# A change to a kernel

A Trainium2 kernel in raw Bass. Each change is traced through the code before it is run; then its result is given, and at the end why.

## The inputs

From the reference program:

~~~python
D_MODEL = 1024
BATCH = 1
SEQ = 256
DEPTH = 2
GRID_W = 64
HEAD_DIM = 64
NA_HEADS = (D_MODEL // 2) // HEAD_DIM
GQA_Q_HEADS = (D_MODEL // 2) // HEAD_DIM
GQA_KV_HEADS = GQA_Q_HEADS // 4
NA_KH_MAX = 8
NA_KW = 16
ROPE_THETA = 10000.0
Q_BLOCK = 128
NA_WIDTH = NA_HEADS * HEAD_DIM
GQA_WIDTH = GQA_Q_HEADS * HEAD_DIM
KV_WIDTH = GQA_KV_HEADS * HEAD_DIM
MIX_WIDTH = NA_WIDTH + GQA_WIDTH
IN_SPLITS = [NA_WIDTH, NA_WIDTH, NA_WIDTH, GQA_WIDTH, KV_WIDTH, KV_WIDTH]
IN_WIDTH = sum(IN_SPLITS)
IN_SPLIT_POINTS = [int(p) for p in np.cumsum(IN_SPLITS)[:-1]]
MEM_LEN = 256
MEM_HEADS = 4
MEM_HEAD_DIM = 128
MEM_WIDTH = MEM_HEADS * MEM_HEAD_DIM
D_FF = ((8 * D_MODEL // 3 + 127) // 128) * 128
CONV_W = 3
EPS = 1e-6
NEG_INF = -1e30
SSD_HEADS = 16
SSD_HEAD_DIM = 64
SSD_WIDTH = SSD_HEADS * SSD_HEAD_DIM
SSD_GROUPS = 4
SSD_STATE = 128
CONV_K = 4
SSD_CHUNK = 128
CONV_DIM = SSD_WIDTH + 2 * SSD_GROUPS * SSD_STATE
ATT_HEADS = 16
ATT_HEAD_DIM = 64
BAND_BLOCK = 128
def setup_inputs(seed=0):
    out = dict(first_inputs(seed))
    for name, value in second_inputs(seed + 1).items():
        if name != "x":
            out[name + "_2"] = value
    return out
def setup_inputs(seed=0):
    import zlib
    import numpy as np
    out = dict(_drawn_inputs(seed))
    spreads = {}
    factors = {'norm_mix': 4.271,
     'gqa_q_norm': 8.0,
     'gqa_k_norm': 8.0,
     'norm_mem_q': 8.0,
     'norm_mem_kv': 7.56,
     'ffn1_norm_2': 4.058,
     'd_skip_2': 37.256,
     'ssd_norm_2': 12.816,
     'q_norm_2': 22.08,
     'k_norm_2': 77.141,
     'ffn2_norm_2': 5.913,
     'conv_b_2': 3.253,
     'dt_bias_2': 2.711,
     'a_log_2': 3.3}
    for name, (base, spread) in spreads.items():
        noise = np.random.default_rng([zlib.crc32(name.encode()), seed]).standard_normal(out[name].shape)
        drawn = base * np.exp(spread * noise) if base else spread * noise
        out[name] = __import__('jax').numpy.asarray(drawn.astype(out[name].dtype))
    for name, factor in factors.items():
        out[name] = (out[name] * factor).astype(out[name].dtype)
    return out
~~~

## The kernel

This version passes the check below. Parts that the changes do not touch are left out, as marked.

~~~python
from contextlib import ExitStack
import numpy as np
import concourse.bass as bass
from concourse import mybir
F32 = mybir.dt.float32
FR = mybir.dt.float32r
I32 = mybir.dt.int32
ALU = mybir.AluOpType
ACT = mybir.ActivationFunctionType
AX = mybir.AxisListType
DEPTH = 2
S = 256
KD = 8
FF = 22
EPS = 1e-6
RAWS = 5
HS = 4
AHEAD = 3
NEG = -1e30
C_ID, C_GAIN, C_COS, C_SIN, C_GR, C_KS, C_LC, C_CA, C_BL, C_ONE, C_HD = 0, 128, 160, 288, 416, 672, 800, 1184, 1568, 1570, 1572
C_N = 1588
P_MIX, P_MQ, P_MKV, P_FFN, P_CW, P_CB, P_QN, P_KN = 0, 8, 16, 24, 32, 164, 208, 209
# ... lines 23 to 30 left out
class Signal:
    def __init__(self, name, step=1):
        self.name, self.step = name, step
        self.sem, self.n, self.at = None, 0, {}
# ... lines 35 to 37 left out
    def then_inc(self, sig, *keys):
        sig.n += sig.step
        for k in keys:
            sig.at[k] = sig.n
        if self.ins is not None:
            self.ins.then_inc(sig.sem, sig.step)
class Queue:
    def __init__(self, eng=None):
        self.eng, self.reached = eng, {}
        self.half = 0
    def wait_ge(self, sig, key=None):
        if self.eng is None:
            return
        v = sig.n if key is None else sig.at[key]
        if v > self.reached.get(sig.name, 0):
            self.reached[sig.name] = v
            self.eng.wait_ge(sig.sem, v)
    def dma(self, dst, src):
        return Issued(self.eng and self.eng.dma_start(dst, src))
    def mm(self, o, l, r, first, last, share=False):
        return Issued(self.eng and self.eng.matmul(o, l, r, start=first, stop=last, skip_group_check=share))
    def turn(self, o, i, ident):
        return Issued(self.eng and self.eng.transpose(o, i, ident))
    def act(self, f, o, i, scale=1.0, bias=0.0, acc=None):
        if self.eng is None:
            return Issued(None)
        if f is ACT.Copy:
            return Issued(self.eng.activation(o, i, f, scale=scale))
        if acc is None:
            return Issued(self.eng.activation(o, i, f, bias=bias, scale=scale))
        return Issued(self.eng.activation(o, i, f, bias=bias, scale=scale, accum_out=acc))
    def tt(self, o, a, b, op):
        return Issued(self.eng and self.eng.tensor_tensor(o, a, b, op))
# ... lines 71 to 76 left out
    def stt(self, o, a, s, b, o0, o1):
        return Issued(self.eng and self.eng.scalar_tensor_tensor(out=o, in0=a, scalar=s, in1=b, op0=o0, op1=o1))
# ... lines 79 to 82 left out
    def total(self, o, i):
        return Issued(self.eng and self.eng.tensor_reduce(o, i, AX.X, ALU.add))
# ... lines 85 to 88 left out
class Steps:
    def __init__(self, gen, rate=0.0):
        self.gen, self.rate, self.owed = gen, rate, 0.0
    def beat(self, rate=None):
        self.owed += self.rate if rate is None else rate
        while self.owed >= 0.999:
            self.owed -= 1
            next(self.gen, None)
    def rest(self):
        for _ in self.gen:
            pass
def build(nc, x, mem, wts, wdt, bias, par, cst, gf, out):
    with ExitStack() as ctx:
# ... lines 102 to 111 stand in the diff
        TMP = sb("TMP", [128, 5144])
        SQ = sb("SQ", [128, 4, 256])
        SS = sb("SS", [128, 16])
        M = sb("M", [128, 12288])
        CST = sb("CST", [128, C_N])
        PAR = sb("PAR", [128, P_N])
        RB = sb("RB", [128, S])
        SM = sb("SM", [128, 1024])
        WD = sb("WD", [128, 128])
        WDHL = sb("WDHL", [128, 256], FR)
        WDH, WDL = WDHL[:, 0:128], WDHL[:, 128:256]
        CUM = WDHL[0:48, :]
        HEAD = sb("HEAD", [48, 16], FR)
        PS = [ctx.enter_context(nc.psum_tensor(f"PS{i}", [128, 512], F32)) for i in range(8)]
        signals = []
        def signal(name, step=1):
            signals.append(Signal(name, step))
# ... lines 129 to 137 left out
        hi, ahi, squared, aout, exped, ready = (
            signal(n) for n in ("hi", "ahi", "squared", "aout", "exped", "ready"))
        lo, alo, xnew, dout, small, added, made = (
# ... lines 141 to 144 left out
        BANK, HALF = {}, {}
        SIDES = [(HH, HL, 0), (GH, GL, 14)]
        WHOLE = tuple(range(7))
# ... lines 148 to 150 left out
        def col(a):
            return CST[:, C_GAIN + a:C_GAIN + a + 1] if a < P_CW else PAR[:, a:a + 1]
# ... lines 153 to 155 left out
        def bank(key):
            return PS[BANK[key]]
        def H(side, k):
            h, _, o = SIDES[side]
            return h[:, o + k, :]
        def Lw(side, k):
            _, l, o = SIDES[side]
# ... lines 163 to 199 left out
        def conv_t(i):
            return TMP[:, i % 8 * 520:i % 8 * 520 + 520]
# ... lines 202 to 220 left out
        NA_RATES = [3, 3, 3] + [1, 1, 0] * 3 + [1, 1, 1]
        NA_PARTS = [3, 3, 3] + [1, 1, 1] + [1, 2, 1] * 2 + [1, 1, 1]
        GQA_RATES = [1, 1, 0] * 5
        MEM_RATES = [2, 2, 2, 1, 1, 0, 1, 1, 2]
        DIL_RATES = [1, 1, 1] + [1, 1, 0] * 3 + [0, 1, 0] * 5
        PREP_RATES = [0, 0, 0] + [0, 1, 0] + [1, 1, 0] + [0, 0, 0] + [1, 0, 0] * 5
        DIL_PARTS = [0, 0, 0] + [2, 2, 1] + [1, 1, 0] * 2 + [0, 1, 0] * 5
        def place(j):
            return j if j < 4 else j + 8 if j < 8 else j - 4
        SSD_RATE = 1.5
        def hidden_at(b):
# ... lines 232 to 238 stand in the diff
            return [p for p in range(FF) if TAPPED[2 * p + u] == n - lag]
        GF = M[:, 0:1024]
        MEMT = TMP[:, 0:2048].rearrange("p (t d) -> p t d", t=2)
        RX, RX2, RM = smc(480, 2), smc(482, 2), smc(484, 2)
        R1, FG = smc(486, 4), smc(1004, 8)
        SCQ = SM[:, 540:560].rearrange("p (t n) -> p t n", t=2)
        SCN, SCM = smc(560, 2), smc(562, 2)
        SCL = SM[:, 580:644].rearrange("p (t n) -> p t n", t=2)
        QC, QS = (SM[:, o:o + 128].rearrange("p (t d) -> p t d", t=2) for o in (660, 788))
        KC = SM[:, 208:528].rearrange("p (t d) -> p t d", t=2)[:, :, 0:64]
# ... lines 249 to 255 left out
        MEMX = M[:, 4096:6144].rearrange("p (k s) -> p k s", k=KD)
        BIAS = M[:, 0:4096].rearrange("p (h k) -> p h k", h=8)
# ... lines 258 to 274 left out
        def na_heads(L):
            hs = []
            for h in range(8):
                p0, m = 64 * (h % 2), h // 2
                hs.append(dict(q=[NQ[p0:p0 + 64, m, t * 128:t * 128 + 128] for t in range(2)],
                               k=[NK[p0:p0 + 64, m, :]] * 2, scale=[SCN[:, t:t + 1] for t in range(2)],
                               bias=BIAS[:, h, :], v=[V1[:, t, h * 64:h * 64 + 64] for t in range(2)], dst=m,
# ... lines 282 to 284 left out
        def gqa_heads(L):
            hs = []
            for h in range(8):
                g, m = h % 2, h // 2
                p0 = 64 * g
                hs.append(dict(q=[GQ[p0:p0 + 64, m, t * 128:t * 128 + 128] for t in range(2)],
                               k=[GK[p0:p0 + 64, :]] * 2,
                               scale=[SCQ[:, t, 2 * m + g:2 * m + g + 1] for t in range(2)], bias=None,
# ... lines 293 to 296 left out
        def mem_heads(L):
            hs = []
            for h in range(4):
                hs.append(dict(q=[MQ[:, h, t * 128:t * 128 + 128] for t in range(2)], k=[MK[:, h, :]] * 2,
                               scale=[SCM[:, t:t + 1] for t in range(2)], bias=None,
# ... lines 302 to 305 left out
        def dil_heads(L):
            hs = []
            for h in range(16):
                p0, m = 64 * (h % 2), h // 2
                hs.append(dict(q=[Q2[p0:p0 + 64, m, t * 128:t * 128 + 128] for t in range(2)],
                               k=[K2[p0:p0 + 64, m, 0:128], K2[p0:p0 + 64, m, :]],
                               scale=[SCL[:, t, 2 * place(m) + h % 2:2 * place(m) + h % 2 + 1] for t in range(2)],
                               bias=cc(C_LC, 384),
# ... lines 314 to 321 left out
        def pe_program(e):
            holds, order, at = {}, list(range(8)), [0]
            def take(key, allowed):
                b = next(x for x in order if x in allowed)
                order.remove(b)
                order.append(b)
                old = holds.get(b)
                for by in (aout, dout, alo, xnew, made):
                    if old in by.at:
                        e.wait_ge(by, old)
                holds[b], BANK[key] = key, b
                return PS[b]
            def low_of(key):
                return glo if key[0] == "g" else alo
# ... lines 336 to 352 left out
            def tm_wide(key, acts, ncol, allowed=WHOLE):
                ps = [take((key, t), allowed)[:, 0:ncol] for t in range(2)]
                for i, (ah, al, made_by) in enumerate(acts):
                    h, o = at[0] // 8, at[0] % 8 * 128
                    e.wait_ge(lo, h)
                    e.wait_ge(low_of(made_by), made_by)
                    wh, wl = WH[:, h % HS, o:o + ncol], WL[:, h % HS, o:o + ncol]
                    last = i == len(acts) - 1
                    at[0] += ncol // 128
                    for t in range(2):
# ... lines 363 to 365 left out
                        done = [(key, t)] if last else []
                        if t == 1 and at[0] % 8 == 0:
                            done.append(("half", h))
                        if done:
                            m.then_inc(tile, *done)
                    HALF[key] = HALF[key, i] = h
                    yield
            def fm_four(keys, acts, st, by, allowed=WHOLE):
                ps = [take(k, allowed)[:, 0:S] for k in keys]
                HALF[keys[0], 0] = at[0] // 8
                for part in range(2):
                    for n in range(4):
                        if part == 0 and n == (3 if st and st[0] in ("mq", "ffn") else 2) and st is not None:
                            turn_x(st, 1, by)
                        for i in range(4 * part, 4 * part + 4):
                            ah, al, made_by = acts[i]
                            h, o = at[0] // 8, at[0] % 8 * 128
                            e.wait_ge(lo, "first" if at[0] < 4 else h)
                            e.wait_ge(low_of(made_by), made_by)
                            wh, wl = WH[:, h % HS, o:o + 128], WL[:, h % HS, o:o + 128]
# ... lines 386 to 389 left out
                            done = [keys[n]] if i == 7 else []
                            if at[0] % 8 == 0:
                                done.append(("half", h))
                            if done:
                                m.then_inc(tile, *done)
                        HALF[keys[n]] = h
            def fm_tile(key, acts, allowed=WHOLE):
                ps = take(key, allowed)[:, 0:S]
                for i, (ah, al, made_by) in enumerate(acts):
                    h, o = at[0] // 8, at[0] % 8 * 128
                    e.wait_ge(lo, h)
                    e.wait_ge(low_of(made_by), made_by)
                    wh, wl = WH[:, h % HS, o:o + 128], WL[:, h % HS, o:o + 128]
                    last = i == len(acts) - 1
                    e.mm(ps, wh, ah, i == 0, False)
                    e.mm(ps, wh, al, False, False)
                    m = e.mm(ps, wl, ah, False, last)
                    at[0] += 1
                    done = [key] if last else []
                    if at[0] % 8 == 0:
                        done.append(("half", h))
# ... lines 411 to 416 stand in the diff
                ps = take(key, allowed)
                for t in range(2):
                    m = e.mm(ps[:, t * 128:t * 128 + 128], cols[t], ident, True, True)
                m.then_inc(spread, key)
            def rms_over(st, allowed=WHOLE):
                e.wait_ge(small, ("rx", st))
                put_over(("rb", st), [RX[:, t:t + 1].to_broadcast([128, 128]) for t in range(2)], allowed)
            def residual(name, acts, st=None, allowed=WHOLE, late=None, first=None):
                for c in range(2):
                    for i, _ in enumerate(tm_wide((name, c), acts, 512, allowed if c or first is None else first)):
                        if c == 1 and st is not None and i == turn_at(len(acts)):
                            turn_x(st, 0, lambda c, t: (xnew, (name, c, t)), allowed)
# ... lines 429 to 431 left out
            def run(gen):
                for _ in gen:
                    pass
            def attention(a, heads, widths, fill, rates, two=True, prep=None):
# ... lines 436 to 458 left out
                def weigh(i):
# ... lines 460 to 464 left out
                    for j in (2 * i, 2 * i + 1):
                        e.wait_ge(aout, heads[j]["v_by"])
                        e.wait_ge(aout, (a, "t", j))
# ... lines 468 to 493 left out
            def block1(L):
# ... lines 495 to 554 left out
                def onward():
                    acts = [(GH[:, m, :], GL[:, m, :], (("na", L), m)) for m in range(4)]
                    yield from residual(("wo1", L), acts, allowed=WT + STB)
                    acts = [(GH[:, m, :], GL[:, m, :], (("gqa", L), m)) for m in range(4, 8)]
# ... lines 559 to 564 left out
                fm_four([("mq", L, m) for m in range(4)], mq, ("mq", L), lambda c, t: (xnew, (("wo2", L), c, t)),
                        WHOLE + STB)
                def values():
                    yield from tm_wide(("mv", L), mkv, 512, WT)
                    acts = [(GH[:, m, :], GL[:, m, :], (("mem", L), m)) for m in range(2)]
                    yield from residual(("mo1", L), acts, allowed=WT)
                fill = Steps(values())
                run(attention(("mem", L), mem_heads(L), [256, 256], fill, MEM_RATES, two=False))
                fill.rest()
                acts = [(GH[:, m, :], GL[:, m, :], (("mem", L), m)) for m in range(2, 4)]
                run(residual(("mo2", L), acts, ("ffn", L), WHOLE + STB))
                ffn, whole = acts_of(("ffn", L), 0), acts_of(("wffn", L), 1)
                fm_four([("up", L, n) for n in range(4)], ffn, ("ffn", L), lambda c, t: (xnew, (("mo2", L), c, t)),
                        WHOLE + STB)
                free = tuple(b for b in WHOLE + STB if b not in [BANK["up", L, n] for n in range(4)])
                turn_even(("wffn", L), 0, free)
                rms_over(("ffn", L), free)
                fm_tile(("up", L, 4), ffn, free)
# ... lines 583 to 589 stand in the diff
                acts = acts_of((f, L), side)
                def turn_hidden(b):
                    for m in range(4 * b, min(4 * b + 4, FF), 2):
                        ps = take((f, L, "ht", m // 2), WHOLE)
                        for i in range(4):
                            t, c = i % 2, m % 4 + i // 2
                            e.wait_ge(dout, ((f, L, "u", b), t))
                            x = e.turn(ps[:, i * 128:i * 128 + 128], hid_t(b, t)[:, c * 128:c * 128 + 128], ident)
                        x.then_inc(turned, (f, L, "ht", m // 2))
                for b in range(6):
                    ncol = 512 if b < 5 else 256
                    for i, _ in enumerate(tm_wide((f, L, "g", b), acts, ncol)):
# ... lines 602 to 605 left out
                    run(tm_wide((f, L, "u", b), acts, ncol))
                acts = [(*G(side, m), (f, L, "g", m)) for m in range(FF)]
                run(residual((f, L, "down"), acts, st, late={8: lambda: turn_hidden(5)}))
            def block2(L):
# ... lines 610 to 614 left out
                mix, whole = acts_of(("mix2", L), side), acts_of(("wmix2", L), 1 - side)
                def turn_qk(b, q, allowed):
# ... lines 617 to 619 left out
                    else:
                        e.wait_ge(aout, ("qk", L, b))
# ... lines 622 to 625 left out
                def dt_raw():
                    ps = take(("dt", L), (6, 7))
                    e.wait_ge(made, ("wdl", L))
                    for k, (ah, al, _) in enumerate(mix):
                        wh, wl = WDH[:, k * 16:k * 16 + 16], WDL[:, k * 16:k * 16 + 16]
# ... lines 631 to 635 left out
                def dt_turn():
                    ps = take(("dtt", L), (6, 7))
                    e.wait_ge(aout, ("dt", L))
# ... lines 639 to 677 left out
                def others():
# ... lines 679 to 682 left out
                    acts = [(GH[:, m, :], GL[:, m, :], (("dil", L), m)) for m in range(8)]
                    yield from residual(("wa", L), acts, allowed=WT + STB)
                def prepared():
# ... lines 686 to 694 left out
                    for g in range(4):
# ... lines 696 to 698 left out
                        e.mm(ps[:, 256:384], XC[:, 8 + g, 128:256], XC[:, 12 + g, 128:256], True, True).then_inc(
# ... lines 700 to 711 left out
                def decay(h):
# ... lines 713 to 715 left out
                    e.mm(ps[:, 0:256], HEAD[:, h:h + 1].to_broadcast([48, 128]), CUM, True, True).then_inc(
# ... lines 717 to 767 left out
                acts = [(GH[:, 8 + m, :], GL[:, 8 + m, :], ("yk", L, m)) for m in range(8)]
# ... lines 769 to 775 left out
        def act_program(e):
# ... lines 777 to 779 left out
            def highs_to(n):
                while e.half <= n:
                    h = e.half
                    e.wait_ge(raw[h % RAWS], h)
                    if h >= HS:
                        e.wait_ge(tile, ("half", h - HS))
                    e.act(ACT.Copy, WH[:, h % HS, :], RAW[:, h % RAWS, :]).then_inc(hi, h)
                    e.half += 1
            def high_x(st, k, gain, side):
                e.wait_ge(turned, ("xt", st, k // 2))
                e.act(ACT.Copy, H(side, k), bank(("xt", st, k // 2))[:, k % 2 * 256:k % 2 * 256 + 256],
                      scale=gain).then_inc(ahi, (st, k))
# ... lines 792 to 836 left out
            def values_out(key, dst, c0, rx_by):
                e.wait_ge(small, rx_by)
                for t in range(2):
# ... lines 840 to 843 left out
                    else:
                        i.then_inc(aout, (key, 1), key)
            def attention(a, heads, widths, fill, rates, two=True, prep=None):
                n, rate = len(heads) // 2, iter(rates)
                tot = 512 if widths[0] == 256 else 384
                def exps(j):
# ... lines 850 to 856 left out
                    for t in range(2):
                        sl = keys_of(widths, t)
                        m = e.act(ACT.Exp, exp_t(a, j)[:, sl], src[:, sl], scale=1.0 if biased else h["scale"][t],
                                  bias=nm[:, t:t + 1], acc=den[:, t:t + 1])
# ... lines 861 to 864 left out
                    else:
                        m.then_inc(aout, (a, "s", j), (a, "e", j))
                def probs(j):
# ... lines 868 to 870 left out
                    e.act(ACT.Copy, prob_t(j)[:, 0:tot], bank((a, "t", j))[:, 0:tot]).then_inc(aout, (a, "t", j))
                def high(i):
                    e.wait_ge(weighed, (a, i))
                    if two:
                        d = heads[2 * i]["dst"]
                        e.act(ACT.Copy, GH[:, d, :], bank((a, "o", i))[:, 0:256]).then_inc(ahi, (a, d))
                        return
                    for j in (2 * i, 2 * i + 1):
                        d = heads[j]["dst"]
                        e.act(ACT.Copy, GH[:, d, :], bank((a, "o", j))[:, 0:256]).then_inc(ahi, (a, d))
# ... lines 881 to 906 left out
            def block1(L):
                side = 1 if L else 0
                pb = L * P1
                if L == 0:
                    for k in range(4):
                        high_x(("mix", 0), k, col(P_MIX + k), 0)
                        if k == 1:
                            e.wait_ge(first_in, 0)
                            e.act(ACT.Copy, WH[:, 0, 0:512], RAW[:, 0, 0:512]).then_inc(hi, "first")
                    e.wait_ge(raw[0], 0)
                    e.act(ACT.Copy, WH[:, 0, 512:1024], RAW[:, 0, 512:1024]).then_inc(hi, 0)
# ... lines 918 to 937 left out
                if L == 0:
                    for k in range(0, KD, 2):
                        e.wait_ge(turned, ("memt", k // 2))
                        e.act(ACT.Copy, MEMX[:, k:k + 2, :].rearrange("p k s -> p (k s)"),
                              bank(("memt", k // 2))[:, :]).then_inc(aout, ("memt", k // 2))
                e.wait_ge(par_in, 0)
                def keys_out():
                    for t in range(2):
# ... lines 946 to 949 left out
                        if t == 0:
                            i.then_inc(aout, key)
                        else:
                            i.then_inc(aout, key, ("gkv", L))
# ... lines 954 to 958 left out
                def memory_key(m):
                    key = ("mk", L, m)
                    e.wait_ge(tile, key)
                    e.act(ACT.Copy, MK[:, m, :], bank(key)[:, 0:S]).then_inc(aout, key)
                def rotated_queries(q):
                    key = ("gqt", L, q)
                    e.wait_ge(turned, key)
                    e.act(ACT.Copy, GQ[:, 2 * q:2 * q + 2, :].rearrange("p m s -> p (m s)"),
                          bank(key)[:, :]).then_inc(aout, key)
                def rotated_keys():
                    key = ("gkt", L)
                    e.wait_ge(turned, key)
                    e.act(ACT.Copy, GK, bank(key)[:, 0:S]).then_inc(aout, key)
                def memory(k):
                    e.act(ACT.Copy, H(1 - side, k), MEMX[:, k, :], scale=col(pb + P_MKV + k)).then_inc(
                        ahi, (("mkv", L), k))
                def others():
# ... lines 976 to 983 left out
                    e.wait_ge(aout)
# ... lines 985 to 1029 left out
                def values():
# ... lines 1031 to 1035 left out
                    for t in range(2):
                        e.wait_ge(tile, (("mv", L), t))
                        i = e.act(ACT.Copy, MV[:, t, :], bank((("mv", L), t))[:, :])
                        if t == 0:
                            i.then_inc(aout, (("mv", L), 0))
                        else:
                            i.then_inc(aout, (("mv", L), 1), ("mv", L))
                    highs((("mv", L), KD - 1))
# ... lines 1044 to 1047 left out
                fill.rest()
                run(residual(("mo2", L), 2, ("ffn", L), lambda k: col(pb + P_FFN + k), 0))
                rest_of_x(("ffn", L), lambda k: col(pb + P_FFN + k), 0, ("up", L, 0))
                def identity(n):
                    ch = n % 2 * FF + n // 2
                    key = ("up", L, n)
                    w = col(pb + P_CW + 44 + ch)
                    if n >= 8:
                        e.wait_ge(glo, ("g", L, (n - 8) // 2))
                    if n < 6:
                        e.wait_ge(dout, key)
# ... lines 1059 to 1067 stand in the diff
                    e.act(ACT.Silu, c, c).then_inc(ready, ("silu", L, 2 * p))
                def high(p):
                    e.wait_ge(made, ("gv", L, p))
                    e.act(ACT.Copy, G(1, p)[0], conv_c(2 * p + 1)).then_inc(ahi, ("g", L, p))
                highs(("up", L, 0))
                e.wait_ge(small, ("rx", ("ffn", L)))
                for c in range(2):
# ... lines 1075 to 1081 stand in the diff
                        for k in range(2 * n - 2, 2 * n + 2):
                            high_x(("wffn", L), k, col(pb + P_FFN + k), 1)
                    for p in pair_at(n, 1, 2):
                        high(p)
                    for d in taps_at(n + 1):
# ... lines 1087 to 1092 stand in the diff
                    run(residual(("down", L), FF, ("f1", 0), lambda k: FG[:, k:k + 1], 1, gained=True))
            def conv_c(n):
                return conv_t(n)[:, 260:516]
            def swiglu(f, L, side, gain, then=(), final=False):
                def hidden(b):
                    for m in range(4 * b, min(4 * b + 4, FF), 2):
                        e.wait_ge(turned, (f, L, "ht", m // 2))
                        e.act(ACT.Copy, G2(side, m)[0], bank((f, L, "ht", m // 2))[:, :]).then_inc(
                            ahi, (f, L, "g", m), (f, L, "g", m + 1))
                for b in range(6):
                    ncol = 512 if b < 5 else 256
                    for i in range(KD):
# ... lines 1105 to 1112 left out
                    for i in range(KD):
                        highs(((f, L, "u", b), i))
                        if i == 0:
                            if b == 0:
                                e.wait_ge(small, ("rx", (f, L)))
                            for t in range(2):
# ... lines 1119 to 1122 left out
                                e.act(ACT.Silu, gate_t(t)[:, 0:ncol], bank(key)[:, 0:ncol],
                                      scale=RX[:, t:t + 1]).then_inc(aout, key)
                run(residual((f, L, "down"), FF, *then, late={9: lambda: hidden(5)}))
            def block2(L):
                side = 0 if L else 1
                pb = DEPTH * P1 + L * P2
# ... lines 1129 to 1135 left out
                e.act(ACT.Copy, WDH[:, :], WD[:, :]).then_inc(ready, ("wdh", L))
                def raw_out(b):
                    for t in range(2):
# ... lines 1139 to 1144 left out
                        if t == 0:
                            i.then_inc(aout, key)
                        else:
                            i.then_inc(aout, key, ("qk", L, b))
                def features(b, q):
# ... lines 1150 to 1153 left out
                    e.act(ACT.Copy, dst, bank(key)[:, :], scale=col(pb + (Q_KN if b in (1, 2) else Q_QN))).then_inc(
                        aout, key)
                def band(m):
                    key = ("xbc", L, m)
                    e.wait_ge(tile, key)
                    e.act(ACT.Identity, band_t(m), bank(key)[:, 0:S], scale=col(pb + Q_CW + m + 48),
                          bias=col(pb + Q_CB + m)).then_inc(ready, ("band", L, m))
# ... lines 1161 to 1177 left out
                for n in range(16):
# ... lines 1179 to 1183 left out
                    if n == 2:
                        e.wait_ge(ssd, ("dt", L))
                        e.act(ACT.Copy, SQ[0:16, 3, :], bank(("dt", L))[0:16, 0:S]).then_inc(aout, ("dt", L))
                    if n == 5:
                        e.wait_ge(small, ("ab", L))
                        e.act(ACT.Exp, U_, AB_, scale=-1.0).then_inc(ready, ("u", L))
                        e.act(ACT.Exp, EA, PAR[:, pb + Q_AL:pb + Q_AL + 16]).then_inc(ready, ("ea", L))
# ... lines 1191 to 1200 left out
                def z_tanh(m):
# ... lines 1202 to 1205 left out
                    e.act(ACT.Tanh, band_t(m), bank(key)[:, 0:S], scale=0.5).then_inc(ready, ("zt", L, m))
# ... lines 1207 to 1232 left out
                def decay(h):
                    e.wait_ge(made, ("seg", L, h))
                    tb, ab = dec_t(h), bank(("dec", L, h))
                    e.act(ACT.Exp, tb[:, 128:256], ab[:, 128:256], bias=L0[:, h:h + 1]).then_inc(aout, ("dec", L, h))
# ... lines 1237 to 1243 left out
                def yk_high(m):
                    e.wait_ge(made, ("yn", L, m))
                    e.act(ACT.Copy, GH[:, 8 + m, :], yn_t(m)).then_inc(ahi, ("yk", L, m))
# ... lines 1247 to 1282 left out
        def dve_program(e):
            def lows(key):
                lows_to(min(HALF[key] + AHEAD, 2 * UNITS - 1))
            def lows_to(n):
                while e.half <= n:
                    h = e.half
                    e.wait_ge(hi, h)
                    e.tt(WL[:, h % HS, :], RAW[:, h % RAWS, :],
                         WH[:, h % HS, :].bitcast(F32), ALU.subtract).then_inc(lo, h)
# ... lines 1292 to 1300 left out
            def newton(n):
# ... lines 1302 to 1305 left out
                e.ts(y.bitcast(I32), t.bitcast(I32), -1.0, 1597463007.0, ALU.mult, ALU.add).then_inc(small)
# ... lines 1307 to 1371 left out
            def settle(c, t):
                xs = X[:, t, c * 512:c * 512 + 512]
# ... lines 1374 to 1381 left out
            def residual(name, n, st=None, gain=None, side=0, gained=False, scaled=False, late=None, behind=False):
                def update(c):
                    for t in range(2):
                        key = ((name, c), t)
                        xs = X[:, t, c * 512:c * 512 + 512]
# ... lines 1387 to 1410 left out
            def attention(a, heads, widths, fill, rates, two=True, prep=None):
# ... lines 1412 to 1418 left out
                def maxima(j):
# ... lines 1420 to 1442 left out
                    if h["bias"] is None:
                        e.wait_ge(small)
                        for t in range(2):
                            e.tt(nm[:, t:t + 1], nm[:, t:t + 1], h["scale"][t], ALU.mult).then_inc(
                                small, (a, "max", j))
                def inverse(j):
# ... lines 1449 to 1451 left out
                    else:
                        e.wait_ge(aout, (a, "e", j))
# ... lines 1454 to 1471 left out
            def block1(L):
                side = 1 if L else 0
                pb = L * P1
                def gain(k):
                    return col(pb + P_MIX + k)
                if L == 0:
                    for k in range(4):
                        low_x(("mix", 0), k, gain(k), 0)
                        if k in (1, 3):
                            o = k // 2 * 512
                            e.wait_ge(hi, 0 if o else "first")
                            e.tt(WL[:, 0, o:o + 512], RAW[:, 0, o:o + 512], WH[:, 0, o:o + 512].bitcast(F32),
                                 ALU.subtract).then_inc(lo, 0 if o else "first")
# ... lines 1485 to 1503 left out
                def key_tile(m):
                    key = ("nk", L, m)
                    e.wait_ge(tile, key)
                    e.tt(NK[:, m, :], bank(key)[:, 0:S], RB[:, :], ALU.mult).then_inc(dout, key)
# ... lines 1508 to 1525 left out
                def rotate_keys():
                    e.wait_ge(tabled, L)
                    for t in range(2):
# ... lines 1529 to 1532 left out
                        e.tt(rot_k(t), rot_k(t), rot_tmp(t), ALU.add).then_inc(made)
                def rotate_queries(t):
# ... lines 1535 to 1538 left out
                    e.tt(rot_q(t), rot_q(t), rot_sq(t), ALU.add).then_inc(made, ("gq", L, t))
                def rotated_scales():
# ... lines 1541 to 1543 left out
                    for t in range(2):
                        e.ts(v3[:, t, :], SUMS1[:, t, :], RX2[:, t:t + 1], EPS, ALU.mult, ALU.add).then_inc(small)
# ... lines 1546 to 1560 left out
                def memory_key(m):
                    key = ("mk", L, m)
                    e.wait_ge(tile, key)
                    e.copy(MK[:, m, :], bank(key)[:, 0:S]).then_inc(dout, key)
# ... lines 1565 to 1620 left out
                def gain_f(k):
                    return col(pb + P_FFN + k)
                run(residual(("mo2", L), 2, ("ffn", L), gain_f, 0))
                lows_to(HALF[("up", L, 0), 0] + AHEAD)
# ... lines 1625 to 1627 left out
                lows(("up", L, 0))
                rms_over(("ffn", L))
                e.wait_ge(dout)
                def taps(n):
                    ch = n % 2 * FF + n // 2
                    key = ("up", L, n)
                    c, w = conv_t(n)[:, 260:516], pb + P_CW + ch
                    e.wait_ge(ready, ("id", L, n))
                    if n < 6:
                        u = conv_t(n)
                        e.stt(c, u[:, 0:256], col(w), c, ALU.mult, ALU.add).then_inc(made)
# ... lines 1639 to 1649 stand in the diff
                    e.wait_ge(made, ("c", L, 2 * p + 1))
                    e.tt(c, conv_t(2 * p)[:, 260:516], c, ALU.mult).then_inc(made, ("gv", L, p))
                def scaled_tile(n):
                    key = ("up", L, n)
# ... lines 1654 to 1660 stand in the diff
                        scaled_tile(n)
                        scaled_tile(n + 1)
                    if n in (5, 6):
                        scaled_tile(n - 1)
# ... lines 1665 to 1670 stand in the diff
                        product(p)
                if L + 1 < DEPTH:
                    run(residual(("down", L), FF, ("mix", L + 1), lambda k: col(pb + P1 + P_MIX + k), 1))
                else:
                    run(residual(("down", L), FF, ("f1", 0), lambda k: FG[:, k:k + 1], 1, gained=True))
            def swiglu(f, L, side, gain, then=(), final=False):
                def hidden(b):
                    for m in range(4 * b, min(4 * b + 4, FF), 2):
                        gh, gl = G2(side, m)
                        e.wait_ge(ahi, (f, L, "g", m))
                        e.tt(gl, bank((f, L, "ht", m // 2))[:, :], gh.bitcast(F32), ALU.subtract).then_inc(
                            alo, (f, L, "g", m), (f, L, "g", m + 1), (f, L, "ht", m // 2))
                def product(b):
                    ncol = 512 if b < 5 else 256
                    for t in range(2):
                        key = ((f, L, "u", b), t)
                        e.wait_ge(tile, key)
                        e.wait_ge(aout, ((f, L, "g", b), t))
# ... lines 1689 to 1719 left out
            def block2(L):
                side = 0 if L else 1
                pb = DEPTH * P1 + L * P2
# ... lines 1723 to 1736 left out
                e.tt(WDL[:, :], WD[:, :], WDH[:, :].bitcast(F32), ALU.subtract).then_inc(made, ("wdl", L))
                def dt_in_tokens():
# ... lines 1739 to 1746 left out
                    e.stt(AB_, X_, -1.0, X_, ALU.mult, ALU.max).then_inc(small, ("ab", L))
                def dt_ratio():
                    e.wait_ge(ready, ("u", L))
                    e.ts(Z_, U_, 2.0, None, ALU.add).then_inc(small)
# ... lines 1751 to 1753 left out
                    e.tt(Z_, U_, Z_, ALU.mult).then_inc(small)
                    e.wait_ge(small)
                    e.tt(Z2_, Z_, Z_, ALU.mult).then_inc(small)
                    e.wait_ge(small)
                    e.ts(P_, Z2_, 1.0 / 17, None, ALU.mult).then_inc(small)
                def dt_series(powers):
                    for n in powers:
                        e.wait_ge(small)
                        e.stt(P_, P_, 1.0 / n, Z2_, ALU.add, ALU.mult).then_inc(small)
                def dt_end():
                    e.wait_ge(small)
                    e.stt(P_, P_, 1.0, Z_, ALU.add, ALU.mult).then_inc(small)
                    e.ts(X_, X_, 0.0, None, ALU.max).then_inc(small)
                    e.wait_ge(small)
                    e.stt(DT, P_, 2.0, X_, ALU.mult, ALU.add).then_inc(small)
# ... lines 1769 to 1773 left out
                def dt_sums():
# ... lines 1775 to 1778 left out
                    e.tt(L0, st[:, 32:48], NA_[:, 0:16], ALU.add).then_inc(dout, ("cum", L))
# ... lines 1780 to 1829 left out
                def z_end(m):
# ... lines 1831 to 1833 left out
                    e.stt(Z[:, m, :], band_t(m), 1.0, bank(key)[:, 0:S], ALU.add, ALU.mult).then_inc(dout, key)
# ... lines 1835 to 1847 left out
                def prepared():
# ... lines 1849 to 1858 left out
                    for g in range(4):
                        key = ("cb", L, g)
                        e.wait_ge(ssd, key)
                        e.tt(CB[:, g * 384:g * 384 + 384], bank(key)[:, 0:384], cc(C_CA, 384), ALU.mult).then_inc(dout, key)
# ... lines 1863 to 1875 left out
                def decay(h):
# ... lines 1877 to 1880 left out
                    e.ts(tb[:, 0:128], ab[:, 0:128], NA_[:, h:h + 1], 0.0, ALU.add, ALU.min).then_inc(made)
                    e.ts(tb[:, 256:384], ab[:, 128:256], NA_[:, 16 + h:17 + h], 0.0, ALU.add, ALU.min).then_inc(
# ... lines 1883 to 2039 left out
        def sp_program(e):
            def half(h):
# ... lines 2042 to 2086 left out
        def _(e):
            sp_program(Queue(e))
        @block.scalar
        def _(e):
            act_program(Queue(e))
        @block.vector
        def _(e):
            dve_program(Queue(e))
        @block.tensor
        def _(e):
            pe_program(Queue(e))
        @block.gpsimd
        def _(e):
# ... lines 2100 to 2114 left out
def weights(d):
    hs = []
    for l in range(DEPTH):
# ... lines 2118 to 2127 left out
        up = d["w_up"][l].reshape(1024, 2, FF, 128).transpose(0, 2, 1, 3).reshape(1024, -1)
# ... lines 2129 to 2173 left out
def constants():
# ... lines 2175 to 2181 left out
    for dim in range(64):
        ax, half, f = dim // 32, (dim % 32) // 16, dim % 16
# ... lines 2184 to 2228 left out
~~~

## The check

Each version is built for the chip and then run in the instruction-level simulator with its race detector on. The run must end, and the outputs must be finite and agree with the reference within bounds. A version can fail by a data race, a semaphore race, a deadlock, NaN or inf, wrong values, a read of memory that it has not written, or a refusal by the build. The simulator fills memory that was never written with NaN and refuses most reads of bytes that still belong to an earlier tile. The race detector takes semaphore waits and drains, with what follows from them, as order. Queue order serves between TensorE's matmuls and transposes, except in the row-tile case below; on another engine it does not order a compute instruction's write after an earlier compute instruction's read, whatever the distance. It also counts as data races, when nothing orders them, two engines on one PSUM bank and 32-partition quadrant, reads included; two matmuls from different row tiles of one tiling mode into one bank and quadrant; and two Pool instructions in which different Q7 cores both read or both write the same 16 partitions, the cores being counted from each operand's start partition. A wait on an engine's compute instruction covers its earlier compute instructions. Most reads of SBUF or PSUM bytes last written under another tensor's name are refused, padding included.

## Change 1, to the kernel above

~~~diff
--- before.py
+++ after.py
@@ -102,10 +102,10 @@
         def sb(name, shape, dt=F32):
             return ctx.enter_context(nc.sbuf_tensor(name, shape, dt))
         X = sb("X", [128, 2, 1024])
-        HH = sb("HH", [128, KD, S], FR)
-        HL = sb("HL", [128, KD, S], FR)
-        GH = sb("GH", [128, FF, S], FR)
-        GL = sb("GL", [128, FF, S], FR)
+        HX = sb("HX", [128, 2, KD, S], FR)
+        HH, HL = HX[:, 0, :, :], HX[:, 1, :, :]
+        GX = sb("GX", [128, 2, FF, S], FR)
+        GH, GL = GX[:, 0, :, :], GX[:, 1, :, :]
         RAW = sb("RAW", [128, RAWS, 1024])
         WH = sb("WH", [128, HS, 1024], FR)
         WL = sb("WL", [128, HS, 1024], FR)
@@ -232,7 +232,7 @@
             return 6 if b == 5 else 3
         def turn_at(n):
             return 0 if n <= 2 else 1 if n <= 4 else 2
-        TAPPED = [6, 6, 7, 7, 8, 9, 9, 10, 11, 11, 12, 12, 13, 14] + [d + 1 for d in range(14, 2 * FF)]
+        TAPPED = [6, 6, 7, 7, 8, 9, 9, 10, 11, 11, 12, 12, 13, 14, 15] + [d + 2 for d in range(15, 2 * FF)]
         def taps_at(n):
             return [d for d in range(2 * FF) if TAPPED[d] == n]
         def pair_at(n, u, lag):
@@ -411,6 +411,23 @@
                     if done:
                         m.then_inc(tile, *done)
                 HALF[key] = h
+            def fm_halves(key, acts, xs, allowed=WHOLE):
+                ps = take(key, allowed)
+                for i, (ah, _, made_by) in enumerate(acts):
+                    h, o = at[0] // 8, at[0] % 8 * 128
+                    e.wait_ge(lo, h)
+                    e.wait_ge(low_of(made_by), made_by)
+                    wh, wl = WH[:, h % HS, o:o + 128], WL[:, h % HS, o:o + 128]
+                    last = i == len(acts) - 1
+                    e.mm(ps[:, :], wh, xs[:, :, i, :], i == 0, False)
+                    m = e.mm(ps[:, 0:S], wl, ah, False, last)
+                    at[0] += 1
+                    done = [key] if last else []
+                    if at[0] % 8 == 0:
+                        done.append(("half", h))
+                    if done:
+                        m.then_inc(tile, *done)
+                HALF[key] = h
             def acts_of(st, side):
                 return [(H(side, k), Lw(side, k), (st, k)) for k in range(KD)]
             def put_over(key, cols, allowed=WHOLE):
@@ -583,7 +600,7 @@
                 turn_even(("wffn", L), 1, (BANK["rb", ("ffn", L)], BANK["up", L, 0]))
                 fm_tile(("up", L, 5), ffn, (BANK["up", L, 1],))
                 for n in range(6, 2 * FF):
-                    fm_tile(("up", L, n), whole)
+                    fm_halves(("up", L, n), whole, GX[:, :, 14:22, :])
                 acts = [(*G(1, m), ("g", L, m)) for m in range(FF)]
                 run(residual(("down", L), acts, ("mix", 1) if L == 0 else ("f1", 0)))
             def swiglu(f, L, side, by, st=None):
@@ -1059,9 +1076,15 @@
                         e.act(ACT.Identity, conv_c(n), conv_t(n)[:, 1:257], scale=w, bias=col(pb + P_CB + ch)).then_inc(
                             ready, ("id", L, n))
                     else:
-                        e.wait_ge(tile, key)
-                        e.act(ACT.Identity, conv_c(n), bank(key)[:, 0:S], scale=w, bias=col(pb + P_CB + ch)).then_inc(
+                        e.wait_ge(made, key)
+                        e.act(ACT.Identity, conv_c(n), conv_t(n)[:, 1:257], scale=w, bias=col(pb + P_CB + ch)).then_inc(
                             ready, ("id", L, n))
+                def rest(n):
+                    key = ("up", L, n)
+                    e.wait_ge(tile, key)
+                    if n >= 8:
+                        e.wait_ge(made, ("c", L, n - 8))
+                    e.act(ACT.Copy, conv_t(n)[:, 1:257], bank(key)[:, S:2 * S]).then_inc(aout, ("rest", L, n))
                 def gate(p):
                     e.wait_ge(made, ("c", L, 2 * p))
                     c = conv_c(2 * p)
@@ -1075,7 +1098,7 @@
                     for t in range(2):
                         e.act(ACT.Copy, even_t(("wffn", L), c, t), X[:, t, c * 512:c * 512 + 512],
                               scale=RX[:, t:t + 1]).then_inc(ready, (("wffn", L), c, t))
-                for n in range(2 * FF + 5):
+                for n in range(2 * FF + 6):
                     if n < 2 * FF:
                         highs(("up", L, n))
                     if n in (1, 3):
@@ -1087,6 +1110,8 @@
                         identity(d)
                     for p in pair_at(n, 0, 1):
                         gate(p)
+                    if 6 <= n < 2 * FF:
+                        rest(n)
                 if L + 1 < DEPTH:
                     run(residual(("down", L), FF, ("mix", L + 1), lambda k: col(pb + P1 + P_MIX + k), 1))
                 else:
@@ -1639,11 +1664,15 @@
                         e.wait_ge(made)
                         e.stt(c, u[:, 2:258], col(w + 88), c, ALU.mult, ALU.add).then_inc(made, ("c", L, n))
                     else:
-                        ps = bank(key)
-                        e.stt(c[:, 1:S], ps[:, 0:S - 1], col(w), c[:, 1:S], ALU.mult, ALU.add).then_inc(made)
+                        u = conv_t(n)
+                        e.stt(c[:, 1:S], u[:, 1:S], col(w), c[:, 1:S], ALU.mult, ALU.add).then_inc(made)
                         e.wait_ge(made)
-                        e.stt(c[:, 0:S - 1], ps[:, 1:S], col(w + 88), c[:, 0:S - 1], ALU.mult, ALU.add).then_inc(
-                            made, ("c", L, n), key)
+                        e.stt(c[:, 0:S - 1], u[:, 2:S + 1], col(w + 88), c[:, 0:S - 1], ALU.mult, ALU.add).then_inc(
+                            made, ("c", L, n))
+                def join(n):
+                    key, u = ("up", L, n), conv_t(n)[:, 1:257]
+                    e.wait_ge(aout, ("rest", L, n))
+                    e.tt(u, u, bank(key)[:, 0:S], ALU.add).then_inc(made, key)
                 def product(p):
                     c = conv_t(2 * p + 1)[:, 260:516]
                     e.wait_ge(ready, ("silu", L, 2 * p))
@@ -1654,7 +1683,7 @@
                     e.wait_ge(tile, key)
                     e.tt(conv_t(n)[:, 1:257], bank(key)[:, 0:S], RB[:, :], ALU.mult).then_inc(dout, key)
                 e.wait_ge(edged, L)
-                for n in range(2 * FF + 5):
+                for n in range(2 * FF + 6):
                     if n < 2 * FF:
                         lows(("up", L, n))
                     if n in (0, 2):
@@ -1665,6 +1694,8 @@
                     if n in (1, 3):
                         for k in range(2 * n - 2, 2 * n + 2):
                             low_x(("wffn", L), k, gain_f(k), 1)
+                    if 6 <= n - 1 < 2 * FF:
+                        join(n - 1)
                     for d in taps_at(n):
                         taps(d)
                     for p in pair_at(n, 1, 1):
~~~

### Trace

1. Hunks in order.
- `HH`/`HL` become views of `HX`, `GH`/`GL` views of `GX`; same bytes in total.
- `TAPPED`: entry 14 stays 15; entries d ≥ 15 go from d+1 to d+2.
- New `fm_halves`: a whole-bank matmul `ps[:, :]` with moving operand `xs[:, :, i, :]`, then `wl` into `ps[:, 0:S]`; signals `tile`.
- Tiles 6..43 use it with `GX[:, :, 14:22, :]`.
- ScalarE `identity(n≥6)` waits `made key` and reads `conv_t(n)[:, 1:257]`. New `rest(n)` copies the upper bank half there and signals `aout ("rest", L, n)`.
- ScalarE loop is 50 trips; `rest(n)` ends trip n.
- VectorE `taps(n≥6)` reads `conv_t(n)` and no longer signals `key`. New `join(n)` adds the lower bank half and signals `made key`.
- VectorE loop is 50 trips; `join(n-1)` runs before the taps.

2. Operands. `SIDES[1]` has offset 14, so `xs[:, :, i, :]` is `GH[:, 14+i]` and `GL[:, 14+i]`, matching `whole`. The step between them is 22·256 = 5632 elements, inside the row and below 32768. The output is 512 fp32, one bank. `start` is set at i = 0 over all 512 columns; later matmuls accumulate. Lower half holds wh·ah + wl·ah and upper half wh·al, so their sum equals the old three products. `low_of(made_by)` is still awaited. `join` has one PSUM input. All legal.

3. Schedule. The old tail gave `TAPPED[14]` = 15, as now. `TAPPED` for 6..15 is 9, 10, 11, 11, 12, 12, 13, 14, 15, 17. ScalarE runs `identity(d)` in trip `TAPPED[d]`−1. For d = 6: `rest(6)` ends trip 6, `join(6)` is in VectorE trip 7, and `identity(6)` is in trip 8. For d = 14: `TAPPED[14]` = 15, so `identity(14)` is in ScalarE trip 14.

4. Does d = 14 close a cycle? In ScalarE trip 14 the order is `identity(14)`, the gates, then `rest(14)`. `identity(14)` executes `e.wait_ge(made, key)` with key `("up", L, 14)`. That key is set only by `join(14)` in VectorE trip 15, which first executes `e.wait_ge(aout, ("rest", L, 14))`. `rest(14)` stands after `identity(14)` on the ScalarE queue, which the Trainium skill's "PSUM — Partial Sum Buffer" states is strict FIFO. That would be a cycle, provided the indices of step 3 are right.

5. Recount of the list. `[6, 6, 7, 7, 8, 9, 9, 10, 11, 11, 12, 12, 13, 14, 15]` by index: 0→6, 1→6, 2→7, 3→7, 4→8, 5→9, 6→9, 7→10, 8→11, 9→11, 10→12, 11→12, 12→13, 13→14, 14→15. Fifteen entries, then `range(15, 44)`, 44 in all. Step 3 stands: `TAPPED[14]` = 15.

6. The condition per tile. `rest(d)` ends ScalarE trip d, so `identity(d)` needs trip ≥ d+1, that is `TAPPED[d]` ≥ d+2.
- d = 6: 9 ≥ 8; d = 7: 10 ≥ 9; d = 8: 11 ≥ 10; d = 9: 11 ≥ 11; d = 10: 12 ≥ 12. All hold.
- d = 11: 12 < 13, fails. `identity(11)` is in trip 11 (`taps_at(12)` = [10, 11]), ahead of `rest(11)`.
- d = 12, 13, 14: 13, 14, 15, each d+1, fail too.
- d ≥ 15 hold.
The first failing tile is 11, earlier than step 4 found.

7. Does the key resolve to something else? `wait_ge` takes `sig.at[key]`. The `Queue(eng=None)` form shows a dry pass filling `at`; its driver is left out. The ScalarE program already waits on keys that VectorE sets, so the tables are complete before emission. In the new code only `join` attaches `("up", L, 11)` to `made`: taps dropped it, and `scaled_tile` uses `dout` for n < 6. The wait value is therefore the count reached at `join(11)`. `made` is incremented by VectorE in the printed lines; VectorE sits at `wait_ge(aout, ("rest", L, 11))` in its trip 12, before that increment. `aout` is incremented only in the ScalarE program in the printed lines, and ScalarE sits in `identity(11)`. Neither count can advance: the cycle is certain at L = 0.

8. Could the run stall or fault earlier? Trips 6 to 11 of layer 0.
- `rest(6)`, slot 6: waits `tile`, writes columns 1:257. `join(6)` waits `aout rest`, reads those columns and the bank. ScalarE's bank read completes before VectorE's. `take` waits `made key` before reuse, and that follows both reads.
- `rest(7)`: slot 7, same chain.
- `rest(8)`, trip 8, slot 0: waits `made ("c", L, 0)`, from `taps(0)` in VectorE trip 6. The earlier ScalarE read `identity(0)` is covered, since `taps(0)` waited `ready ("id", L, 0)`.
- `rest(9)` needs `taps(1)`, trip 6; `rest(10)` needs `taps(2)`, trip 7. Both are reachable.
- `identity(8)` and `identity(9)` in trip 10: `join(9)` is in VectorE trip 10, needing `rest(9)` from ScalarE trip 9. Before it VectorE trip 9 runs `taps(5)`, `taps(6)`, whose identities are in ScalarE trip 8. No cycle.
- `identity(10)` in trip 11: `join(10)` in VectorE trip 11 needs `rest(10)`, end of trip 10. It runs.

9. Same-engine neighbours on VectorE. `taps(n)` reads `u` written by `join(n)`; the chain `made key` → `identity` → `ready id` orders them. The taps for n ≥ 6 read `u[:, 1:256]` and `u[:, 2:257]`, columns 1..256 of the slot, all written by `rest`; no padding column is read. The shifts match the old `ps[:, 0:S-1]` and `ps[:, 1:S]`.

10. Slots 6 and 7. Columns 1:257 of these slots (TMP 3121.. and 3641..) were not written by tiles 6 and 7 before. `rest(6)` and `rest(7)` wait only on `tile`. Earlier users of those TMP bytes are defined in lines left out. The printed chain runs from the `mo2` residual through `turn_even` to tile 6, so the attention phase precedes these writes; no race is shown by printed lines.

11. Banks. Tiles 4 and 5 release through `dout`, tiles ≥ 6 through `join` one trip later. With seven banks in `WHOLE`, TensorE runs ahead until it waits on `("up", L, 11)` or on weights, and joins the stall. The tail is in range: `TAPPED[43]` = 45, lag 2 gives 47 < 50.

12. Weighing. Operands are legal, the arithmetic is preserved and trips up to `identity(10)` are ordered. The cycle `identity(11)` → `made ("up", 0, 11)` → `join(11)` → `aout ("rest", 0, 11)` → `rest(11)`, queued behind `identity(11)`, holds on every schedule. A race on slots 6 and 7 is only a possibility with no printed support. The forecast is a deadlock in the first FFN convolution loop.

Verdict before the run: it deadlocks (chance of passing: 2 in 100).

### Result

The version deadlocked.

~~~text
DeadlockException: Deadlock detected!
simulate(): machine quiescent with 65 timeline(s) still parked — deadlock:
  core 0 I-11118: parked on SemWait { wait: SyncWait { sync_type: semaphore, id: 128, ant_name: Some("s_lo"), wait_mode: sem_ge_imm, wait_value: Some(59), wait_reg: None }, receive_overhead_ns: 29 }
  core 0 I-1777: pa
~~~

## Trying a fix

Step 6 found it: `TAPPED` puts `identity(11)` before `rest(11)`, likewise 12 to 14. The message, cut after I-1777, names no queue; `s_lo` 59 is likely TensorE awaiting half 57, since VectorE's `lows(("up", 0, 12))` precedes `join(11)` and needs ScalarE's blocked trip 12.

~~~diff
--- before.py
+++ after.py
@@ -233,5 +233,5 @@
         def turn_at(n):
             return 0 if n <= 2 else 1 if n <= 4 else 2
-        TAPPED = [6, 6, 7, 7, 8, 9, 9, 10, 11, 11, 12, 12, 13, 14, 15] + [d + 2 for d in range(15, 2 * FF)]
+        TAPPED = [6, 6, 7, 7, 8, 9, 9, 10, 11, 11, 12] + [d + 2 for d in range(11, 2 * FF)]
         def taps_at(n):
             return [d for d in range(2 * FF) if TAPPED[d] == n]
~~~

Every tile from 6 on now has `TAPPED[d]` at least d+2, so `identity(d)` follows both `rest(d)` and the `highs` of trip d+1 that VectorE needs before `join(d)`. The list keeps 44 entries and ends at 45, inside 50 trips. Gates, products and `glo` waits move with the tiles. Remaining risk: a race over columns 1:257 of slots 6 and 7, or a left-out line tied to the old schedule; neither has printed support. Chance of passing: 85 in 100.

The patched version passed the check.

The run confirms that the deadlock is gone; the patched version was not run on a chip. The patch cures the fault: `rest(d)` precedes `identity(d)` for every tile from 6 on, and the change's matmuls stay whole. It gives up one trip of lead for the taps of tiles 11 to 14. The try's half 57 and its need for ScalarE's trip 12 guess at left-out lines; the pass tests neither.

## Why change 1 failed

The rule comes from the code: a key that one queue waits for must not depend on an increment that the same queue issues later. Before the change, `identity` waited on `tile`, which TensorE signals without any later ScalarE instruction, so an entry of d+1 sufficed.

A chip would hang too (not run): the Trainium skill's "Debugging Trainium Hangs" lists unsatisfiable semaphore waits as a cause of hangs.

The trace in hindsight. Step 6 decided it: its condition fails at exactly the entries that the repair alters.

Step 7's "VectorE sits at `wait_ge(aout, ("rest", L, 11))`" rests on the left-out `highs`. `lows(("up", L, 12))` comes first in that trip, so VectorE may park earlier on `hi`; the cycle holds either way. Step 8 skipped the `glo` wait in `identity`, whose increments are left out. Steps 7 and 10 also leaned on left-out lines.

The patched version keeps `rest(6)`, `rest(7)` and `fm_halves` unchanged, so step 10's possible race and step 2's legality are settled for the checker. Step 11's stall "on weights" fits the `s_lo` wait.

To carry over. When a change inserts a stage that passes from one engine to another and back in a hand-scheduled loop, derive the minimum lag between producer and final consumer on the same queue. Then test every entry of the schedule table against it, hand-written entries included.
